# A change to a kernel

A Trainium2 kernel in raw Bass. Each change is traced through the code before it is run; then its result is given, and at the end why.

## The inputs

From the reference program:

~~~python
D_MODEL = 1024
BATCH = 1
SEQ = 256
DEPTH = 1
HEAD_DIM = 64
ROT_DIM = HEAD_DIM // 4
ROPE_THETA = 500000.0
N_HEADS_A = 8
MOBA_BLOCK = 256
MOBA_TOPK = 3
MOBA_CHUNK = 64
DIL_PAIRS = ((128, 1), (512, 4), (2048, 16))
HEADS_PER_GROUP_B = 4
N_HEADS_B = HEADS_PER_GROUP_B * len(DIL_PAIRS)
WIDTH_A = N_HEADS_A * HEAD_DIM
WIDTH_B = N_HEADS_B * HEAD_DIM
WIDTH_B_OUT = HEADS_PER_GROUP_B * HEAD_DIM
IN_COLS = 3 * WIDTH_A + 3 * WIDTH_B + 2 * D_MODEL
N_EXPERTS = 32
TOP_K = 4
D_FF = D_MODEL
SWIGLU_LIMIT = 7.0
SWIGLU_ALPHA = 1.702
EXPERT_BLOCK = 128
NORM_EPS = 1e-5
kernel_name = "moba_dilated_gated_moe_hybrid"
_drawn_inputs = setup_inputs
def setup_inputs(seed: int = 0) -> dict:
    key = jax.random.key(seed)
    ks = jax.random.split(key, 20)
    f32 = jnp.float32
    nrm = lambda k, shape, s: jax.random.normal(k, shape, f32) * s
    L, D, E, F = DEPTH, D_MODEL, N_EXPERTS, D_FF
    return {
        "x": nrm(ks[0], (BATCH, SEQ, D), 1.0),
        "ln_mix_g": 1.0 + nrm(ks[1], (L, D), 0.02),
        "w_in": nrm(ks[2], (L, D, IN_COLS), D ** -0.5),
        "b_gate_a": nrm(ks[3], (L, D), 0.02),
        "b_gate_b": nrm(ks[4], (L, D), 0.02),
        "w_o_a": nrm(ks[5], (L, WIDTH_A, D), WIDTH_A ** -0.5),
        "w_o_b": nrm(ks[6], (L, WIDTH_B_OUT, D), WIDTH_B_OUT ** -0.5),
        "w_out": nrm(ks[7], (L, D, D), D ** -0.5),
        "ln_ffn_g": 1.0 + nrm(ks[8], (L, D), 0.02),
        "w_router": nrm(ks[9], (L, D, E), D ** -0.5),
        "b_router": nrm(ks[10], (L, E), 0.01),
        "w_gate": nrm(ks[11], (L, E, D, F), D ** -0.5),
        "b_gate": nrm(ks[12], (L, E, F), 0.01),
        "w_up": nrm(ks[13], (L, E, D, F), D ** -0.5),
        "b_up": nrm(ks[14], (L, E, F), 0.01),
        "w_down": nrm(ks[15], (L, E, F, D), F ** -0.5),
        "b_down": nrm(ks[16], (L, E, D), 0.01),
        "ln_final_g": 1.0 + nrm(ks[17], (D,), 0.02),
    }
def setup_inputs(seed=0):
    import zlib
    import numpy as np
    out = dict(_drawn_inputs(seed))
    spreads = {}
    factors = {'b_gate_a': 8.0,
     'b_gate_b': 21.472,
     'b_gate': 23.994,
     'b_up': 34.946,
     'b_down': 22.798,
     'ln_final_g': 23.799,
     'ln_mix_g': 2.675,
     'b_router': 3.093}
    for name, (base, spread) in spreads.items():
        noise = np.random.default_rng([zlib.crc32(name.encode()), seed]).standard_normal(out[name].shape)
        drawn = base * np.exp(spread * noise) if base else spread * noise
        out[name] = __import__('jax').numpy.asarray(drawn.astype(out[name].dtype))
    for name, factor in factors.items():
        out[name] = (out[name] * factor).astype(out[name].dtype)
    return out
~~~

## The kernel

This version passes the check below. Parts that the changes do not touch are left out, as marked.

~~~python
from contextlib import ExitStack
import concourse.bass as bass
from concourse import mybir
P = 128
D = 1024
KT = D // P
SEQ = 256
NB = SEQ // P
HD = 64
HEADS_A = 8
HEADS_G = 4
DILATIONS = (1, 4, 16)
BAND = 128
NG = len(DILATIONS)
WIDTH_A = HEADS_A * HD
WIDTH_B = NG * HEADS_G * HD
QKV = 3 * WIDTH_A + 3 * WIDTH_B
ROT = 16
SCALE = HD ** -0.5
# ... lines 20 to 22 left out
SLOTS = 64
MAX_OVER = SEQ * TOP_K // (SLOTS + 1)
# ... lines 25 to 39 left out
CHUNK = 512
QK_CHUNKS = {0: 0, 1: 4, 3: 8, 4: 12, 5: 16}
V_CHUNKS = {2: (0, 512), 6: (512, 512), 7: (1024, 256)}
# ... lines 43 to 45 left out
QA, KA, QB, KB = 0, 4, 8, 14
C_ID, C_TRI, C_ONE, C_IOTA, C_EID, C_COS, C_SIN, C_PAIR = 0, 128, 256, 384, 448, 449, 481, 513
N_CONST = 577
MASK_A = [(0, 128), (128, 256)]
MASK_B = [(384, 384), (768, 768)]
N_MASK = 1536
def shape_constants():
# ... lines 53 to 61 left out
    half = ROT // 2
    inv = np.float32(500000.0) ** (-np.arange(half, dtype=np.float32) / np.float32(half))
# ... lines 64 to 69 left out
    for b in range(NB):
        keys = P * (b + 1)
        back = (row + P * b) - np.arange(keys)[None, :]
        at = MASK_A[b][0]
        m[:, at:at + keys][back >= 0] = 0.0
        for g, dil in enumerate(DILATIONS):
            at = MASK_B[b][0] + g * keys
            m[:, at:at + keys][(back >= 0) & (back % dil == 0) & (back <= dil * BAND)] = 0.0
    return c, m
def layer(nc, x, ln_mix_g, w_in, b_gate_a, b_gate_b, w_o_a, w_o_b, w_out, ln_ffn_g, w_router, b_router,
# ... lines 80 to 85 left out
    with ctx:
        wg_at = nc.sbuf_base + (-nc.sbuf_base) % 32
        wg = sb("wg", [P, KT, D])
        wu = sb("wu", [P, KT, D])
        wd = sb("wd", [P, KT, D])
        slots = [wu[:, 0:4, :], wu[:, 4:8, :], wd[:, 0:4, :], wd[:, 4:8, :]]
        slots = [s.rearrange("p a f -> p (a f)").rearrange("p (k c) -> p k c", c=CHUNK) for s in slots]
        w_hi = nc.alloc_sbuf_tensor_at("w_hi", [P, 2, KT, CHUNK], F32R, offset=wg_at)
        w_lo = nc.alloc_sbuf_tensor_at("w_lo", [P, 4, KT, CHUNK], F32R, offset=wg_at + KT * D * 4)
        woa = wu[:, 0:4, :]
        wob = wu[:, 4:6, :]
        wo_hi, wo_lo = [t[:, 0:2].rearrange("p s k c -> p (s k c)").rearrange("p (k n) -> p k n", n=D) for t in (w_hi, w_lo)]
# ... lines 98 to 101 left out
        h_t = sb("h_t", [P, KT, SEQ])
        h_lo = nc.alloc_sbuf_tensor_at("h_lo", [P, NB, KT, P], F32R, offset=xn_at)
        h_hi = nc.alloc_sbuf_tensor_at("h_hi", [P, NB, KT, P], F32R, offset=xn_at + NB * D * 4)
        o_hi, o_lo = [t[:].rearrange("p b k t -> p (b k t)").rearrange("p (k t) -> p k t", t=SEQ) for t in (h_hi, h_lo)]
        attn = sb("attn", [P, 20 * SEQ + N_MASK])
        qk_t = attn[:, 0:20 * SEQ].rearrange("p (k t) -> p k t", t=SEQ)
        msk = attn[:, 20 * SEQ:20 * SEQ + N_MASK]
        mix_t = qk_t[:, 0:8, :]
        gates_at = nc.sbuf_base + (-nc.sbuf_base) % 32
        gates = sb("gates", [P, 2, KT, SEQ])
        o_t = sb("o_t", [P, 6, SEQ])
# ... lines 113 to 123 left out
        p_t = [work[:, 3072:3840], work[:, 3840:4608]]
# ... lines 125 to 132 left out
        w_rt = sb("w_rt", [P, KT, E])
        b_rt = sb("b_rt", [P, E])
        stat = sb("stat", [P, 64])
        ring = [attn[:, 8 * SEQ:24 * SEQ].rearrange("p (k c) -> p k c", c=D), slot_wv]
        ring += [t[:, 4 * j:4 * j + 4, :] for t in (wg, wu) for j in range(2)]
        ring += [slot_gt, wd[:, 0:4, :], wd[:, 4:8, :], slot_xh]
        y_out, g_fin = ring[0][:, 0:NB, :], ring[8][:, 0, :]
        def every_fourth(ap, r):
            return ap[:, :].rearrange("p (c r) -> p r c", r=RUN)[:, r, :]
        x_rows, g_act, sig = work[:, 1792:2304], v_tok[:, 1, 768:1280], attn[:, 24 * SEQ:26 * SEQ]
        a_rows = nc.alloc_sbuf_tensor_at("a_rows", [P, 512], F32, offset=rows_at)[:]
        u_act = a_rows
        y_bufs = [attn[:, 0:D], attn[:, D:2 * D]]
        b_dn = [y_bufs[1][0:E, 512 * h:512 * h + 512] for h in range(2)]
        x_g = o_t[:, 3:5, :].rearrange("p a t -> p (a t)").rearrange("p (k c) -> p k c", c=SLOTS)
        a_t = o_t[:, 0:2, :].rearrange("p a t -> p (a t)").rearrange("p (k c) -> p k c", c=SLOTS)
        sel_t = o_t[:, 2, :]
        sel = work[:, 0:128].rearrange("p (b c) -> p b c", c=SLOTS)
        pick_bias = nc.alloc_sbuf_tensor_at("pick_bias", [P, 2 * SLOTS], F32R, offset=work_at + 128 * 4)
        bias_hi = nc.alloc_sbuf_tensor_at("bias_hi", [P, 2, 512], F32R, offset=gates_at)
        sel_p = work[:, 1536:1792].rearrange("p (b c) -> p b c", c=2 * SLOTS)
        iota_o = work[:, 256:320]
        pick = [work[:, at:at + 128].rearrange("p (k e) -> p k e", e=E) for at in (384, 512)]
        pick_p = work[:, 640:768].rearrange("p (k e) -> p k e", e=E)
        logits = work[:, 768:832].rearrange("p (b e) -> p b e", e=E)
        chosen = work[:, 832:896].rearrange("p (b e) -> p b e", e=E)
        prob = work[:, 896:960].rearrange("p (b e) -> p b e", e=E)
        pos = work[:, 960:1024].rearrange("p (b e) -> p b e", e=E)
        prob_t = work[0:E, 1024:1280]
        tab = work[0:E, 1280:1344]
        offs = work[:, 1344:1360]
        top_v = work[:, 1400:1416]
        top_f = work[:, 1416:1424]
        top_e = work[:, 1424:1432]
        top_i = sb("top_i", [P, NB, 8], U32)
        over_i = sb("over_i", [1, 20], I32)
# ... lines 169 to 175 stand in the diff
        iota = cst[:, C_IOTA:C_IOTA + 64]
        pairs_id = cst[:, C_PAIR:C_PAIR + 64].rearrange("p (h e) -> p h e", e=E)
        ld_x = [sem(f"ld_x{b}") for b in range(NB)]
        ld_mix, ld_cst, ld_msk, ld_rows, ld_small = sem("ld_mix"), sem("ld_cst"), sem("ld_msk"), sem("ld_rows"), sem("ld_small")
        ld_first = [sem(f"ld_first{q}") for q in range(PARTS)]
        ld_chunk = [sem(f"ld_chunk{s}") for s in range(4)]
        ld_wo, ld_wout, ld_gfin, ld_bdn = sem("ld_wo"), sem("ld_wout"), sem("ld_gfin"), sem("ld_bdn")
        ld_ring = [sem(f"ld_ring{s}") for s in range(RING)]
        wo_used = sem("wo_used")
        o_hi_ready, o_lo_ready = sem("o_hi_ready"), sem("o_lo_ready")
        oproj_done, wout_done = sem("oproj_done"), sem("wout_done")
        sq_act = sem("sq_act")
        sq_done, var_ready, rstd_ready, xn_ready = sem("sq_done"), sem("var_ready"), sem("rstd_ready"), sem("xn_ready")
        neg_half = sem("neg_half")
        rows_turned, cols_ready = sem("rows_turned"), sem("cols_ready")
        x_turned, h_ready, h_lo_ready = sem("x_turned"), sem("h_ready"), sem("h_lo_ready")
        hi_ready, lo_ready = sem("hi_ready"), sem("lo_ready")
        proj_done, proj_read = sem("proj_done"), sem("proj_read")
        rot_step, rotated = sem("rot_step"), sem("rotated")
        qk_turned, qk_ready = sem("qk_turned"), sem("qk_ready")
        scored, soft_step, row_max, exp_done, probs_ready = sem("scored"), sem("soft_step"), sem("row_max"), sem("exp_done"), sem("probs_ready")
        p_turned, p_ready = sem("p_turned"), sem("p_ready")
        pv_done, o_ready = sem("pv_done"), sem("o_ready")
        gate_done, gate_read = sem("gate_done"), sem("gate_read")
        gates_ready = sem("gates_ready")
        mix_step, mix_ready = sem("mix_step"), sem("mix_ready")
        res_ready = sem("res_ready")
        ld_bias, bias_hi_ready, bias_lo_ready = sem("ld_bias"), sem("bias_hi_ready"), sem("bias_lo_ready")
        logit_done, rt_step = sem("logit_done"), sem("rt_step")
        rt_exp_in, rt_exp = sem("rt_exp_in"), sem("rt_exp")
        chosen_ready, prob_ready = sem("chosen_ready"), sem("prob_ready")
# ... lines 207 to 226 left out
        units += [("b", 2 * q + j, b) for q in range(HEADS_G // 2) for b in range(NB) for j in range(2)]
        N_UNITS = len(units)
# ... lines 229 to 233 left out
        def unit_blocks(u):
            kind, h, b = units[u]
            if kind == "a":
                return [(0, 0, 0, HD * h, True, True), (1, 128, 0, HD * h, True, False),
                        (1, 256, 1, HD * h, False, True)]
            last = NG * (b + 1) - 1
            return [(b, P * (g * (b + 1) + kb), kb, WIDTH_A + HD * (HEADS_G * g + h),
                     g == 0 and kb == 0, g * (b + 1) + kb == last) for g in range(NG) for kb in range(b + 1)]
# ... lines 242 to 244 left out
        def width(u):
            return len(unit_blocks(u)) * P
        def parts_after(u):
            return [(GATE_CHUNK0 + 1 + u // 4, q) for q in ((0,), (1,), (2, 3), ())[u % 4]]
        n_soft = [sum(len(unit_rows(v)) for v in range(u)) for u in range(N_UNITS + 1)]
# ... lines 250 to 252 left out
        def _(sp):
            sp.dma_start(xs[:, 0, :], x_v[0]).then_inc(ld_x[0], 16)
            def chunk(c):
                if c >= 4:
                    sp.wait_ge(proj_done, NB * (c - 3))
                n = V_CHUNKS[c][1] if c in V_CHUNKS else CHUNK
                sp.dma_start(slots[c % 4][:, :, 0:n], win_v[:, :, CHUNK_COL[c]:CHUNK_COL[c] + n])\
                  .then_inc(ld_chunk[c % 4], 16)
            def piece(n, e):
                m, j = n % PIECES // 2, n % 2
                sp.dma_start(ring[n % RING][:], expert_v[m][e, j]).then_inc(ld_ring[n % RING], 16)
            sp.dma_start(cst[:], consts).then_inc(ld_cst, 16)
            for q in range(PARTS):
                sp.dma_start(slots[0][:, 2 * q:2 * q + 2, :], win_v[:, 2 * q:2 * q + 2, 0:CHUNK]).then_inc(ld_first[q], 16)
            sp.dma_start(xs[:, 1, :], x_v[1]).then_inc(ld_x[1], 16)
            for c in range(1, 4):
                chunk(c)
            for r in range(1, 3):
                sp.dma_start(rows[8 * r:8 * r + 8, :], row_v[r]).then_inc(ld_rows, 16)
            sp.dma_start(rows_f[:], ln_ffn_g[0].rearrange("(j c) -> j c", c=RUN * P)).then_inc(ld_rows, 16)
            chunk(4)
            sp.dma_start(msk, masks).then_inc(ld_msk, 16)
            for part in range(2):
                for h in range(2):
                    at = 2 * E * part + E * h
                    sp.dma_start(bias_raw[at:at + E, 0, :], b_gate[0][:, 512 * h:512 * h + 512]).then_inc(ld_bias, 16)
                    sp.dma_start(bias_raw[at:at + E, 1, :], b_up[0][:, 512 * h:512 * h + 512]).then_inc(ld_bias, 16)
            sp.dma_start(w_rt[:].rearrange("p (j r) e -> p j r e", r=RUN), w_router[0].rearrange("(j p r) e -> p j r e", p=P, r=RUN))\
              .then_inc(ld_small, 16)
            sp.dma_start(b_rt[:], b_router.broadcast_to([P, E])).then_inc(ld_small, 16)
            for c in range(5, N_CHUNKS):
                chunk(c)
            sp.wait_ge(gate_done, 8)
            sp.dma_start(woa, w_o_a[0].rearrange("(k p) n -> p k n", p=P)).then_inc(ld_wo, 16)
            sp.dma_start(wob, w_o_b[0].rearrange("(k p) n -> p k n", p=P)).then_inc(ld_wo, 16)
            for h in range(2):
# ... lines 289 to 295 stand in the diff
            piece(1, 0)
            sp.wait_ge(oproj_done, KT)
            for n in range(2, 6):
                piece(n, 0)
            sp.wait_ge(mix_ready, KT)
            piece(6, 1)
            for h in range(2):
                sp.wait_ge(wo_used, h + 1)
                piece(7 + h, 1)
            for h in range(2):
                sp.dma_start(b_dn[h], b_down[0][:, 512 * h:512 * h + 512]).then_inc(ld_bdn, 16)
            sp.wait_ge(logit_done, NB)
            piece(9, 1)
            for n in range(RING, E * PIECES):
                sp.wait_ge(pieces_used, n - RING + 1)
                piece(n, n // PIECES)
            sp.wait_ge(pieces_used, E * PIECES - 3)
            sp.dma_start(g_fin, ln_final_g.rearrange("(a d) -> a d", a=1).broadcast_to([P, D])).then_inc(ld_gfin, 16)
            sp.wait_ge(over_ready, 1)
            count = sp.value_load(over_i[0:1, 16:17], min_val=0, max_val=MAX_OVER)
            with sp.If(count > 0):
                with sp.Fori(0, count) as k:
                    e = sp.value_load(over_i[0:1, bass.ds(k, 1)], min_val=0, max_val=E - 1)
                    for q in range(PIECES):
                        sp.wait_ge(pieces_used, (k + E - 1) * PIECES + q + 1)
                        piece(E * PIECES + q, e)
            for b in range(NB):
                for h in range(2):
                    sp.wait_ge(fin_ready, 2 * b + h + 1)
                    sp.dma_start(out_v[b][:, 512 * h:512 * h + 512], y_out[:, b, 512 * h:512 * h + 512]).then_inc(stored, 16)
            sp.wait_ge(stored, 32 * NB)
# ... lines 327 to 335 left out
        def _(act):
            act.dma_start(rows[0:8, :], row_v[0]).then_inc(ld_mix, 16)
            def split_hi(c, q):
                n = V_CHUNKS[c][1] if c in V_CHUNKS else CHUNK
                act.activation(w_hi[:, c % 2, 2 * q:2 * q + 2, 0:n], slots[c % 4][:, 2 * q:2 * q + 2, 0:n], ACT.Copy)\
                   .then_inc(hi_ready, 1)
            def chunk_loaded(c):
                if c == N_CHUNKS:
                    act.wait_ge(ld_wo, 32)
                else:
                    act.wait_ge(ld_chunk[c % 4], 16 * (c // 4 + (c % 4 > 0)))
            def split_hi_chunk(c):
                chunk_loaded(c)
                for q in range(PARTS):
                    split_hi(c, q)
            for q in range(PARTS):
                act.wait_ge(ld_first[q], 16)
                split_hi(0, q)
            act.wait_ge(ld_x[1], 16)
            act.activation(work[:, 1024:2048], xs[:, 1, :], ACT.Square, accum_out=stat[:, 1:2]).then_inc(sq_act, 1)
            split_hi_chunk(1)
            qk_seen = 0
            for c in range(8):
                for b in range(NB):
                    act.wait_ge(proj_done, NB * c + b + 1)
                    if c in QK_CHUNKS:
                        if qk_seen >= 2:
                            act.wait_ge(qk_turned, qk_seen - 1)
                        act.activation(stage[b], ps[:, PROJ[c % 2][b], :], ACT.Copy).then_inc(proj_read, 1)
                        qk_seen += 1
                    else:
                        at, n = V_CHUNKS[c]
                        act.activation(v_tok[:, b, at:at + n], ps[:, PROJ[c % 2][b], 0:n], ACT.Copy).then_inc(proj_read, 1)
                if c + 2 <= GATE_CHUNK0:
# ... lines 370 to 376 stand in the diff
                    s = n_soft[u] + n
                    act.wait_ge(row_max, s + 1)
                    act.activation(probs[u % 2][:, at:at + w], masked[u % 2][:, at:at + w], ACT.Exp,
                                   bias=stat[:, 20 + (s % 4):21 + (s % 4)], scale=SCALE,
# ... lines 381 to 387 stand in the diff
            act.wait_ge(cols_ready, 2)
            act.wait_ge(bias_lo_ready, 1)
            tiles_out = 0
            for u in range(N_UNITS):
                if u >= 2:
                    act.wait_ge(p_turned, u - 1)
                exps(u)
                evac_gate(u)
                for c, q in parts_after(u):
                    if q == 0:
                        chunk_loaded(c)
                        act.wait_ge(gate_done, 4 * (c - GATE_CHUNK0 - 1))
                    split_hi(c, q)
                while tiles_out < len(tile_end) and 2 * tile_end[tiles_out] + 2 <= u - 1:
                    evac_o(tiles_out)
                    tiles_out += 1
            def split_o(t0, t1):
                act.wait_ge(o_ready, t1)
                act.activation(o_hi[:, t0:t1, :], o_t[:, t0:t1, :], ACT.Copy).then_inc(o_hi_ready, 1)
            act.wait_ge(gate_done, 16)
            split_o(0, 5)
            split_hi(N_CHUNKS + 1, 0)
            split_hi(N_CHUNKS + 1, 1)
            evac_o(5)
            split_o(5, 6)
            act.wait_ge(gate_read, 16)
            for v in (gates[:, :, 0:2, :], gates[:, :, 2:KT, :]):
                act.activation(v, v, ACT.Sigmoid).then_inc(gates_ready, 1)
            for b in range(NB):
                act.wait_ge(rt_exp_in, b + 1)
# ... lines 418 to 422 left out
            def turned_selection(pairs, bank=DN):
                act.wait_ge(sel_turned, pairs)
                act.activation(sel_t, ps[:, bank, 0:SEQ], ACT.Copy).then_inc(sel_t_ready, 1)
            def gathered_out(n):
                act.wait_ge(gathered, n + 1)
                act.activation(x_rows, ps[:, X, :], ACT.Copy).then_inc(x_rows_ready, 1)
            def turned_activation(n):
                act.wait_ge(a_turned, n + 1)
                act.activation(a_t.rearrange("p (h j) c -> p j h c", h=2),
                               ps[:, G, :].rearrange("p (j h c) -> p j h c", h=2, c=SLOTS), ACT.Copy)\
                   .then_inc(a_t_ready, 1)
            def item_out(n, side, y_pair):
                act.wait_ge(pieces_used, n * PIECES + 6)
                for h in range(2):
                    act.activation(y_pair[SLOTS * side:SLOTS * side + SLOTS, 512 * h:512 * h + 512],
                                   ps[SLOTS * h:SLOTS * h + SLOTS, DN, :], ACT.Copy).then_inc(y_ready, 1)
# ... lines 439 to 452 left out
            act.activation(prob_t, ps[0:E, DN, 0:SEQ], ACT.Copy).then_inc(prob_t_ready, 1)
# ... lines 454 to 474 left out
        def _(pe):
            def turn(out_ap, in_ap):
                n = in_ap.shape[0]
                return pe.transpose(out_ap, in_ap, ident[0:n, 0:n])
# ... lines 479 to 498 left out
            def lo_by_hi(c, b, bank, n, last=False):
                pe.wait_ge(h_lo_ready, 2 * (b + 1))
                for k in range(KT):
                    mm = pe.matmul(ps[:, bank, 0:n], h_lo[:, b, k, :], w_hi[:, c % 2, k, 0:n],
                                   start=False, stop=(last and k == KT - 1))
                return mm
            def hi_by_lo(c, b, bank, n, last=False):
                for k in range(KT):
                    if k % 2 == 0:
                        pe.wait_ge(lo_ready, PARTS * c + k // 2 + 1)
                    mm = pe.matmul(ps[:, bank, 0:n], h_hi[:, b, k, :], w_lo[:, c % 4, k, 0:n],
                                   start=False, stop=(last and k == KT - 1))
                return mm
            for c in range(8):
                if c == 7:
                    pe.wait_ge(ld_rows, 48)
                    pe.wait_ge(cols_ready, 1)
                    turn(ps[:, 7, 0:24], rows[:])
                    for r in range(RUN):
                        mm = turn(ps[:, 7, 24 + 2 * r:26 + 2 * r], every_fourth(rows_f, r))
                    mm.then_inc(rows_turned, 1)
                n = V_CHUNKS[c][1] if c in V_CHUNKS else CHUNK
                for b in range(NB):
                    bank = PROJ[c % 2][b]
                    if c == 0 and b == 0:
                        turn_input(0)
                    if c >= 2:
                        pe.wait_ge(proj_read, NB * (c - 2) + b + 1)
                    for k in range(KT):
                        if k % 4 == 0:
                            pe.wait_ge(h_ready, 2 * b + k // 4 + 1)
                        if k % 2 == 0:
                            pe.wait_ge(hi_ready, PARTS * c + k // 2 + 1)
                        pe.matmul(ps[:, bank, 0:n], h_hi[:, b, k, :], w_hi[:, c % 2, k, 0:n], start=(k == 0), stop=False)
                    if b == 0:
                        lo_by_hi(c, b, bank, n)
                        if c == 0:
                            turn_input(1)
                        mm = hi_by_lo(c, b, bank, n, last=True)
                    else:
                        hi_by_lo(c, b, bank, n)
                        mm = lo_by_hi(c, b, bank, n, last=True)
# ... lines 541 to 567 stand in the diff
                if t % 4 == 0:
                    pe.wait_ge(hi_ready, PARTS * (c + 1))
                    pe.wait_ge(lo_ready, PARTS * (c + 1))
                if t >= 2:
                    pe.wait_ge(gate_read, t - 1)
# ... lines 573 to 586 stand in the diff
                mm.then_inc(p_turned, 1)
            def weigh_values(q):
                t = unit_out(2 * q)[0]
                pe.wait_ge(p_ready, 2 * q + 2)
                if t >= 2:
                    pe.wait_ge(o_ready, t - 1)
                for n in range(len(unit_blocks(2 * q))):
# ... lines 594 to 613 stand in the diff
                    pe.matmul(ps[:, MIX[m % 4], columns], wo_hi[:, k, P * m:P * m + P], o_hi[:, k, :],
                              start=(k == tiles[0]), stop=False)
                    pe.matmul(ps[:, MIX[m % 4], columns], wo_hi[:, k, P * m:P * m + P], o_lo[:, k, :], start=False, stop=False)
                    mm = pe.matmul(ps[:, MIX[m % 4], columns], wo_lo[:, k, P * m:P * m + P], o_hi[:, k, :],
# ... lines 618 to 625 stand in the diff
            pe.wait_ge(lo_ready, PARTS * (N_CHUNKS + 1))
            pe.wait_ge(o_lo_ready, 1)
            mixer_a(0)
            for m in range(KT):
                if m == 1:
                    pe.wait_ge(o_ready, 6)
                if m + 1 < KT:
                    mixer_a(m + 1)
                if m == 0:
                    pe.wait_ge(lo_ready, PARTS * (N_CHUNKS + 1) + 2)
                    pe.wait_ge(o_lo_ready, 2)
                mixer_product(m, range(4, 6), slice(SEQ, 2 * SEQ)).then_inc(oproj_done, 1)
            pe.wait_ge(ld_wout, 32)
            def out_product(b, h, ks=range(KT)):
                for k in ks:
                    if b == 0 and h == 0:
                        pe.wait_ge(mix_ready, k + 1)
                    mm = pe.matmul(ps[:, 2 + 2 * b + h, :], mix_t[:, k, P * b:P * b + P],
                                   wo[:, k, 512 * h:512 * h + 512], start=(k == 0), stop=(k == KT - 1))
                    if (b, h) == (1, 1) and k % 4 == 3:
                        mm.then_inc(wo_used, 1)
                if k == KT - 1 and (b, h) != (1, 1):
                    mm.then_inc(wout_done, 1)
            def turn_residual(b, h):
                pe.wait_ge(res_ready, 2 * b + h + 1)
                if b == 1:
                    pe.wait_ge(h_ready, 4 + h + 1)
                for k in range(4):
                    mm = turn(ps[:, 6 + h, P * k:P * k + P], every_fourth(xs[:, b, 512 * h:512 * h + 512], k))
                mm.then_inc(x_turned, 1)
            def logits_of(b, ks=range(KT)):
                for k in ks:
                    if k % 4 == 0:
                        pe.wait_ge(h_ready, 4 + 2 * b + k // 4 + 1)
                    mm = pe.matmul(ps[:, b, 0:E], h_t[:, k, P * b:P * b + P], w_rt[:, k, :],
                                   start=(k == 0), stop=(k == KT - 1))
                if k == KT - 1:
                    mm.then_inc(logit_done, 1)
            low, high = range(0, 4), range(4, KT)
# ... lines 665 to 677 left out
            out_product(1, 1, range(6, KT))
            logits_of(0, range(0, 4))
            turn_residual(1, 1)
            logits_of(0, range(4, KT))
# ... lines 682 to 690 left out
            def gather(n):
                pe.wait_ge(sel_ready, n + 1)
                for b in range(NB):
                    for h in range(2):
                        mm = pe.matmul(ps[SLOTS * h:SLOTS * h + SLOTS, X, :], sel[:, b, :],
                                       xs[:, b, 512 * h:512 * h + 512], start=(b == 0), stop=(b == NB - 1),
                                       skip_group_check=True)
# ... lines 698 to 708 left out
            def product(m, e, bank, lhs, bias=True, again=None):
                if bias:
                    if m == 0:
                        pe.wait_ge(pick_ready, e + 1)
                    pe.matmul(ps[:, bank, :], pick_bias[:], bias_tab[:, m, :], start=True, stop=False, skip_group_check=True)
                    if m == 0:
                        pe.wait_ge(xg_ready, e + 1)
                for j in range(2):
                    n = (E if again is not None else e) * PIECES + 2 * m + j
                    pe.wait_ge(ld_ring[n % RING], (n // RING + 1 if again is None else again + (n // RING + 1)) * 16)
                    for r in range(RUN):
                        k = RUN * j + r
                        for h in range(2):
                            mm = pe.matmul(ps[SLOTS * h:SLOTS * h + SLOTS, bank, :], lhs[:, k, :],
                                           ring[n % RING][:, r, 512 * h:512 * h + 512],
                                           start=(k == 0 and not bias), stop=(k == KT - 1), skip_group_check=True)
# ... lines 725 to 734 left out
            def combine(pairs, slots, y_pair, bs=range(NB)):
                pe.wait_ge(sel_t_ready, pairs)
                for b in bs:
                    for h in range(2):
                        mm = pe.matmul(ps[:, Y + 2 * b + h, :], sel_t[0:slots, P * b:P * b + P],
                                       y_pair[0:slots, 512 * h:512 * h + 512], start=False, stop=False,
                                       skip_group_check=True)
# ... lines 742 to 751 left out
            def pair(i, first=False, last=False):
                for side in range(2):
# ... lines 754 to 772 left out
                    elif side == 1:
# ... lines 774 to 776 left out
                    if side == 0 and first:
                        pe.wait_ge(ld_bdn, 32)
                        for b in range(NB):
                            for h in range(2):
                                pe.matmul(ps[:, Y + 2 * b + h, :], prob_t[:, P * b:P * b + P],
                                          b_dn[h], start=True, stop=False, skip_group_check=True)
# ... lines 783 to 802 left out
        def _(dve):
# ... lines 804 to 821 left out
            def input_out(b):
                for h in range(2):
                    dve.wait_ge(x_turned, 2 * b + h + 1)
                    dve.tensor_tensor(h_hi[:, b, 4 * h:4 * h + 4, :],
                                      ps[:, 2 + 2 * b + h, :].rearrange("p (k t) -> p k t", t=P),
                                      spread(cols[:, 4 * h:4 * h + 4], (4, P)), ALU.mult).then_inc(h_ready, 1)
                for h in range(2):
                    dve.wait_ge(h_ready, 2 * b + h + 1)
                    for k in range(4 * h, 4 * h + 4):
                        ins = dve.scalar_tensor_tensor(h_lo[:, b, k, :], ps[:, 2 + 2 * b + h, P * (k % 4):P * (k % 4) + P],
                                                       cols[:, k:k + 1], h_hi[:, b, k, :], ALU.mult, ALU.subtract)
                    ins.then_inc(h_lo_ready, 1)
            def split_lo(c, q):
                n = V_CHUNKS[c][1] if c in V_CHUNKS else CHUNK
                dve.wait_ge(hi_ready, PARTS * c + q + 1)
                dve.tensor_tensor(w_lo[:, c % 4, 2 * q:2 * q + 2, 0:n], slots[c % 4][:, 2 * q:2 * q + 2, 0:n],
                                  w_hi[:, c % 2, 2 * q:2 * q + 2, 0:n], ALU.subtract).then_inc(lo_ready, 1)
# ... lines 839 to 850 left out
            def qk_out(c):
                nonlocal turned_out
                t0 = QK_CHUNKS[c]
                for b in range(NB):
                    dve.wait_ge(qk_turned, turned_out + 1)
                    dve.tensor_copy(qk_t[:, t0:t0 + 4, P * b:P * b + P],
                                    ps[:, 2 + b, :].rearrange("p (k t) -> p k t", t=P)).then_inc(qk_ready, 1)
                    turned_out += 1
            for c in range(8):
                for q in range(PARTS):
                    split_lo(c + 1, q)
                if c == 7:
                    dve.wait_ge(rows_turned, 2)
                    dve.tensor_copy(cols[:, 0:24], ps[:, 7, 0:24])
                    dve.tensor_copy(cols[:, 24:32].rearrange("p (j r) -> p r j", r=RUN),
                                    ps[:, 7, 24:32].rearrange("p (r j) -> p r j", r=RUN)).then_inc(cols_ready, 1)
                if c in QK_CHUNKS:
                    for b in range(NB):
                        dve.wait_ge(proj_read, NB * c + b + 1)
                        s = stage[b].rearrange("p (h d) -> p h d", d=HD)
                        ra = rot_a.rearrange("p (h d) -> p h d", d=ROT)
                        rb = rot_b.rearrange("p (h d) -> p h d", d=ROT)
                        cos = cst[:, C_COS + ROT * b:C_COS + ROT * b + ROT].rearrange("p (a d) -> p a d", a=1)
                        sin = cst[:, C_SIN + ROT * b:C_SIN + ROT * b + ROT].rearrange("p (a d) -> p a d", a=1)
                        if steps:
                            dve.wait_ge(rotated, seen)
                        dve.tensor_tensor(ra, s[:, :, 0:ROT], cos.broadcast_to([P, 8, ROT]), ALU.mult).then_inc(rot_step, 1)
                        dve.tensor_tensor(rb[:, :, 0:8], s[:, :, 8:16], sin[:, :, 0:8].broadcast_to([P, 8, 8]), ALU.mult)\
                           .then_inc(rot_step, 1)
                        dve.tensor_tensor(rb[:, :, 8:16], s[:, :, 0:8], sin[:, :, 8:16].broadcast_to([P, 8, 8]), ALU.mult)\
                           .then_inc(rot_step, 1)
                        steps += 3
                        dve.wait_ge(rot_step, steps)
                        dve.tensor_tensor(s[:, :, 0:ROT], ra, rb, ALU.add).then_inc(rotated, 1)
                        seen += 1
                if c >= 1 and (c - 1) in QK_CHUNKS:
                    qk_out(c - 1)
            dve.wait_ge(ld_msk, 16)
            dve.wait_ge(qk_turned, 10)
# ... lines 890 to 900 stand in the diff
                                             1.0, HIDE, ALU.add, ALU.max, stat[:, 28 + n:29 + n]).then_inc(soft_step, 1)
                    soft_steps += 1
                    dve.wait_ge(soft_step, soft_steps)
                    if s >= 4:
                        dve.wait_ge(exp_done, s - 3)
                    dve.tensor_scalar(stat[:, 20 + (s % 4):21 + (s % 4)], stat[:, 28 + n:29 + n], -SCALE, None, ALU.mult)\
                       .then_inc(row_max, 1)
            def divide(u):
                nonlocal soft_steps
                for n, (b, at, w, _m) in enumerate(unit_rows(u)):
                    s = n_soft[u] + n
                    dve.wait_ge(exp_done, s + 1)
                    dve.reciprocal(stat[:, 34 + (s % 4):35 + (s % 4)], stat[:, 24 + (s % 4):25 + (s % 4)]).then_inc(soft_step, 1)
                    soft_steps += 1
                    dve.wait_ge(soft_step, soft_steps)
# ... lines 916 to 935 stand in the diff
            def split_o(n, t0, t1):
                dve.wait_ge(o_hi_ready, n)
                dve.tensor_tensor(o_lo[:, t0:t1, :], o_t[:, t0:t1, :], o_hi[:, t0:t1, :], ALU.subtract)\
                   .then_inc(o_lo_ready, 1)
            dve.wait_ge(gate_done, 16)
            split_o(1, 0, 5)
            split_lo(N_CHUNKS + 1, 0)
            split_lo(N_CHUNKS + 1, 1)
            split_o(2, 5, 6)
            for m in range(KT):
                dve.wait_ge(gates_ready, 1 if m < 2 else 2)
                dve.wait_ge(oproj_done, m + 1)
                ta, tb = work[:, 512 * (m % 2):512 * (m % 2) + 256], work[:, 512 * (m % 2) + 256:512 * (m % 2) + 512]
                dve.tensor_tensor(ta, ps[:, MIX[m % 4], 0:SEQ], gates[:, 0, m, :], ALU.mult).then_inc(mix_step, 1)
                dve.tensor_tensor(tb, ps[:, MIX[m % 4], SEQ:2 * SEQ], gates[:, 1, m, :], ALU.mult).then_inc(mix_step, 1)
                dve.wait_ge(mix_step, 2 * m + 2)
                dve.tensor_tensor(mix_t[:, m, :], ta, tb, ALU.add).then_inc(mix_ready, 1)
            dve.wait_ge(mix_ready, KT)
            rt = 0
            def step(ins):
                nonlocal rt
                rt += 1
                ins.then_inc(rt_step, 1)
                dve.wait_ge(rt_step, rt)
            def residual(b, h):
                q = slice(512 * h, 512 * h + 512)
                if (b, h) == (1, 1):
                    dve.wait_ge(wo_used, 2)
                else:
                    dve.wait_ge(wout_done, 2 * b + h + 1)
                dve.tensor_tensor(xs[:, b, q], xs[:, b, q], ps[:, 2 + 2 * b + h, :], ALU.add).then_inc(res_ready, 1)
                dve.wait_ge(res_ready, 2 * b + h + 1)
            def squares(b, h):
# ... lines 969 to 1033 left out
            def select_p(steps, side, e, slot_ids=iota_b):
                half = sel_p[:, :, SLOTS * side:SLOTS * side + SLOTS]
                dve.tensor_tensor(half, slot_ids, at_expert(pos, e), ALU.is_equal).then_inc(selp_step, 1)
                dve.wait_ge(selp_step, steps)
                return dve.tensor_tensor(half, half, at_expert(prob, e), ALU.mult)
# ... lines 1039 to 1119 left out
            for n in range(2 * NB):
                b, h = divmod(n, 2)
                half = xs[:, b, 512 * h:512 * h + 512]
                dve.wait_ge(combined, (count + E // 2) * 4 - (2 * NB - 1 - n))
                dve.tensor_tensor(half, half, ps[:, Y + n, :], ALU.add).then_inc(res_ready, 1)
# ... lines 1125 to 1138 left out
def kernel(**inputs):
# ... lines 1140 to 1147 left out
    for name, a in given.items():
        arrays[f"in_{name}_dram"] = a
        args.append(nc.dram_tensor(f"in_{name}_dram", a.shape, _mybir.dt.from_np(a.dtype), kind="ExternalInput").ap())
    out = nc.dram_tensor("out_dram", (1, SEQ, D), _mybir.dt.float32, kind="ExternalOutput").ap()
# ... lines 1152 to 1154 left out
~~~

## The check

Each version is built for the chip and then run in the instruction-level simulator with its race detector on. The run must end, and the outputs must be finite and agree with the reference within bounds. A version can fail by a data race, a semaphore race, a deadlock, NaN or inf, wrong values, a read of memory that it has not written, or a refusal by the build. The simulator fills memory that was never written with NaN and refuses most reads of bytes that still belong to an earlier tile. The race detector takes semaphore waits and drains, with what follows from them, as order. Queue order serves between TensorE's matmuls and transposes, except in the row-tile case below; on another engine it does not order a compute instruction's write after an earlier compute instruction's read, whatever the distance. It also counts as data races, when nothing orders them, two engines on one PSUM bank and 32-partition quadrant, reads included; two matmuls from different row tiles of one tiling mode into one bank and quadrant; and two Pool instructions in which different Q7 cores both read or both write the same 16 partitions, the cores being counted from each operand's start partition. A wait on an engine's compute instruction covers its earlier compute instructions. Most reads of SBUF or PSUM bytes last written under another tensor's name are refused, padding included.

## Change 1, to the kernel above

~~~diff
--- before.py
+++ after.py
@@ -169,7 +169,10 @@
         ps = ctx.enter_context(nc.psum_tensor("ps", [P, 8, 512], F32))
         G, U, X, DN, Y = 0, 1, 2, 3, 4
         PROJ = ((0, 1), (4, 5))
-        MIX = (0, 1, 6, 7)
+        MIX = (0, 6, 7, 1)
+        GATE, PV = 0, 1
+        SCORES = ((2, 3), (4, 5), (6, 7), (2, 3), (4, 5), (6, 2), (4, 5), (6, 2))
+        BANKS_OF = (None, None, None, 0, 1, 3, 4, 5)
         ident = cst[:, C_ID:C_ID + P]
         tri = cst[:, C_TRI:C_TRI + P]
         ones = cst[:, C_ONE:C_ONE + P]
@@ -289,7 +292,7 @@
                 sp.wait_ge(gate_done, 12 + 4 * h)
                 sp.dma_start(wo[:, 4 * h:4 * h + 4, :], w_out[0].rearrange("(k p) n -> p k n", p=P)[:, 4 * h:4 * h + 4, :])\
                   .then_inc(ld_wout, 16)
-            sp.wait_ge(scored, N_UNITS)
+            sp.wait_ge(scored, N_UNITS // 2)
             sp.wait_ge(row_max, n_soft[N_UNITS])
             piece(0, 0)
             sp.wait_ge(pv_done, N_UNITS // 2)
@@ -370,7 +373,7 @@
                     split_hi_chunk(c + 2)
             def evac_gate(t):
                 act.wait_ge(gate_done, t + 1)
-                act.activation(gates[:, t // 8, t % 8, :], ps[:, t % 2, 0:SEQ], ACT.Identity,
+                act.activation(gates[:, t // 8, t % 8, :], ps[:, GATE, SEQ * (t % 2):SEQ * (t % 2) + SEQ], ACT.Identity,
                                bias=cols[:, 8 + t:9 + t]).then_inc(gate_read, 1)
             def exps(u):
                 for n, (b, at, w, _m) in enumerate(unit_rows(u)):
@@ -381,7 +384,7 @@
                                    accum_out=stat[:, 24 + (s % 4):25 + (s % 4)]).then_inc(exp_done, 1)
             def evac_o(t):
                 act.wait_ge(pv_done, tile_end[t] + 1)
-                act.activation(o_t[:, t, :], ps[:, 6 + t % 2, 0:SEQ], ACT.Copy).then_inc(o_ready, 1)
+                act.activation(o_t[:, t, :], ps[:, PV, SEQ * (t % 2):SEQ * (t % 2) + SEQ], ACT.Copy).then_inc(o_ready, 1)
             act.wait_ge(ld_bias, 16 * 8)
             act.activation(bias_hi[2 * E:P], bias_raw[2 * E:P], ACT.Copy).then_inc(bias_hi_ready, 1)
             act.activation(bias_tab[0:2 * E], bias_raw[0:2 * E], ACT.Copy).then_inc(bias_hi_ready, 1)
@@ -541,27 +544,31 @@
                     mm.then_inc(proj_done, 1)
                 if c >= 1 and (c - 1) in QK_CHUNKS:
                     turn_qk(c - 1)
-            def scores(u):
+            def score_parts(u):
                 kind, h, b = units[u]
-                base = 2 + 2 * (u % 2)
-                if u >= 2:
-                    pe.wait_ge(p_ready, u - 1)
-                elif u == 1:
-                    pe.wait_ge(proj_read, NB * 8)
+                base = SCORES[u // 2][u % 2]
                 if kind == "a":
                     r = HD * (h % 2)
                     q, k = qk_t[r:r + HD, QA + h // 2, :], qk_t[r:r + HD, KA + h // 2, :]
-                    pe.matmul(ps[:, base, 0:128], q[:, 0:128], k[:, 0:128], start=True, stop=True)
-                    mm = pe.matmul(ps[:, base, 128:384], q[:, 128:256], k[:, 0:256], start=True, stop=True)
-                else:
-                    keys = P * (b + 1)
-                    for g in range(NG):
-                        hh = HEADS_G * g + h
-                        r = HD * (hh % 2)
-                        q, k = qk_t[r:r + HD, QB + hh // 2, :], qk_t[r:r + HD, KB + hh // 2, :]
-                        at = g * keys
-                        mm = pe.matmul(ps[:, base + at // 512, at % 512:at % 512 + keys], q[:, P * b:P * b + P],
-                                       k[:, 0:keys], start=True, stop=True)
+                    return [(ps[:, base, 0:128], q[:, 0:128], k[:, 0:128]),
+                            (ps[:, base, 128:384], q[:, 128:256], k[:, 0:256])]
+                keys = P * (b + 1)
+                parts = []
+                for g in range(NG):
+                    hh = HEADS_G * g + h
+                    r = HD * (hh % 2)
+                    q, k = qk_t[r:r + HD, QB + hh // 2, :], qk_t[r:r + HD, KB + hh // 2, :]
+                    at = g * keys
+                    parts.append((ps[:, base + at // 512, at % 512:at % 512 + keys], q[:, P * b:P * b + P], k[:, 0:keys]))
+                return parts
+            def scores(q):
+                if BANKS_OF[q] is not None:
+                    pe.wait_ge(p_ready, 2 * BANKS_OF[q] + 2)
+                elif q == 1:
+                    pe.wait_ge(proj_read, NB * 8)
+                for even, odd in zip(score_parts(2 * q), score_parts(2 * q + 1)):
+                    for out_ap, lhs, rhs in (even, odd):
+                        mm = pe.matmul(out_ap, lhs, rhs, start=True, stop=True)
                 mm.then_inc(scored, 1)
             def gate_tile(t):
                 c = GATE_CHUNK0 + t // 4
@@ -573,14 +580,15 @@
                 elif t == 0:
                     pe.wait_ge(proj_read, NB * 7)
                 cut = slice(P * (t % 4), P * (t % 4) + P)
+                dst = ps[:, GATE, SEQ * (t % 2):SEQ * (t % 2) + SEQ]
                 for k in range(KT):
-                    pe.matmul(ps[:, t % 2, 0:SEQ], w_hi[:, c % 2, k, cut], h_hi[:, :, k, :], start=(k == 0), stop=False)
-                    pe.matmul(ps[:, t % 2, 0:SEQ], w_hi[:, c % 2, k, cut], h_lo[:, :, k, :], start=False, stop=False)
-                    mm = pe.matmul(ps[:, t % 2, 0:SEQ], w_lo[:, c % 4, k, cut], h_hi[:, :, k, :],
-                                   start=False, stop=(k == KT - 1))
+                    pe.matmul(dst, w_hi[:, c % 2, k, cut], h_hi[:, :, k, :], start=(k == 0), stop=False, skip_group_check=True)
+                    pe.matmul(dst, w_hi[:, c % 2, k, cut], h_lo[:, :, k, :], start=False, stop=False, skip_group_check=True)
+                    mm = pe.matmul(dst, w_lo[:, c % 4, k, cut], h_hi[:, :, k, :],
+                                   start=False, stop=(k == KT - 1), skip_group_check=True)
                 mm.then_inc(gate_done, 1)
             def turn_probs(u):
-                base = 2 + 2 * (u % 2)
+                base = SCORES[u // 2][u % 2]
                 pe.wait_ge(probs_ready, n_soft[u + 1])
                 for (_b, at, _k, _v, _f, _l) in unit_blocks(u):
                     mm = turn(ps[:, base + at // 512, at % 512:at % 512 + P], probs[u % 2][:, at:at + P])
@@ -594,20 +602,23 @@
                     for u in (2 * q, 2 * q + 1):
                         (b, at, kb, v, first, last) = unit_blocks(u)[n]
                         half = unit_out(u)[1]
-                        mm = pe.matmul(ps[HD * half:HD * half + HD, 6 + t % 2, P * b:P * b + P],
+                        at_t = SEQ * (t % 2) + P * b
+                        mm = pe.matmul(ps[HD * half:HD * half + HD, PV, at_t:at_t + P],
                                        v_tok[:, kb, v:v + HD], p_t[u % 2][:, at:at + P], start=first, stop=last,
                                        skip_group_check=True)
                 mm.then_inc(pv_done, 1)
             pe.wait_ge(qk_ready, 10)
             pe.wait_ge(cols_ready, 2)
             scores(0)
-            for u in range(N_UNITS):
-                gate_tile(u)
-                if u + 1 < N_UNITS:
-                    scores(u + 1)
-                turn_probs(u)
-                if u >= 2 and u % 2 == 0:
-                    weigh_values(u // 2 - 1)
+            for q in range(N_UNITS // 2):
+                gate_tile(2 * q)
+                if q + 1 < N_UNITS // 2:
+                    scores(q + 1)
+                turn_probs(2 * q)
+                if q >= 1:
+                    weigh_values(q - 1)
+                gate_tile(2 * q + 1)
+                turn_probs(2 * q + 1)
             weigh_values(N_UNITS // 2 - 1)
             def mixer_product(m, tiles, columns):
                 for k in tiles:
@@ -618,8 +629,8 @@
                                    start=False, stop=(k == tiles[-1]))
                 return mm
             def mixer_a(m):
-                if m < 2:
-                    pe.wait_ge(gate_read, 15 + m)
+                if m == 0:
+                    pe.wait_ge(gate_read, 16)
                 elif m >= 4:
                     pe.wait_ge(mix_ready, m - 3)
                 mixer_product(m, range(0, 4), slice(0, SEQ))
@@ -890,11 +901,13 @@
             soft_steps = 0
             def row_maxima(u):
                 nonlocal soft_steps
-                base = 2 + 2 * (u % 2)
-                flat = ps[:, base:base + 2, :].rearrange("p a c -> p (a c)")
-                dve.wait_ge(scored, u + 1)
+                base = SCORES[u // 2][u % 2]
+                flat = ps[:, base:base + -(-width(u) // 512), :].rearrange("p a c -> p (a c)")
+                dve.wait_ge(scored, u // 2 + 1)
                 if u >= 2:
                     dve.wait_ge(exp_done, n_soft[u - 1])
+                if u >= 1:
+                    dve.wait_ge(row_max, n_soft[u])
                 for n, (b, at, w, mk) in enumerate(unit_rows(u)):
                     s = n_soft[u] + n
                     dve.tensor_tensor_reduce(masked[u % 2][:, at:at + w], flat[:, at:at + w], msk[:, mk:mk + w],
@@ -916,20 +929,21 @@
                     pr = probs[u % 2][:, at:at + w]
                     dve.tensor_scalar(pr, pr, stat[:, 34 + (s % 4):35 + (s % 4)], None, ALU.mult).then_inc(probs_ready, 1)
             def probs_out(u):
-                base = 2 + 2 * (u % 2)
+                base = SCORES[u // 2][u % 2]
                 w = width(u)
                 dve.wait_ge(p_turned, u + 1)
                 if u >= 2:
                     dve.wait_ge(pv_done, u // 2)
-                dve.tensor_copy(p_t[u % 2][:, 0:w], ps[:, base:base + 2, :].rearrange("p a c -> p (a c)")[:, 0:w])\
+                dve.tensor_copy(p_t[u % 2][:, 0:w], ps[:, base:base + -(-w // 512), :].rearrange("p a c -> p (a c)")[:, 0:w])\
                    .then_inc(p_ready, 1)
             dve.wait_ge(bias_hi_ready, 1)
             dve.tensor_tensor(bias_tab[2 * E:P], bias_raw[2 * E:P], bias_hi[2 * E:P], ALU.subtract).then_inc(bias_lo_ready, 1)
             row_maxima(0)
+            row_maxima(1)
             for u in range(N_UNITS):
                 divide(u)
-                if u + 1 < N_UNITS:
-                    row_maxima(u + 1)
+                if u + 2 < N_UNITS:
+                    row_maxima(u + 2)
                 for c, q in parts_after(u):
                     split_lo(c, q)
                 probs_out(u)
~~~

### Trace

1. The hunks, in order.
- Constants: MIX becomes (0, 6, 7, 1); GATE = bank 0, PV = bank 1; the SCORES bank table and BANKS_OF are new.
- SP: the wait on scored drops to N_UNITS // 2.
- ACT evac_gate: reads bank 0, columns SEQ*(t%2) onward, instead of bank t%2.
- ACT evac_o: reads bank 1, half t%2, instead of bank 6 + t%2.
- PE scores: one call per pair q; the matmuls of units 2q and 2q+1 are interleaved; waits come from BANKS_OF; one scored increment per pair.
- PE gate_tile: dst is half t%2 of bank 0.
- PE turn_probs: base comes from SCORES.
- PE weigh_values: writes bank 1 at SEQ*(t%2) + P*b.
- PE main loop: now runs over pairs.
- PE mixer_a: only m == 0 waits, on gate_read 16.
- DVE row_maxima: new base and width, waits scored u//2 + 1, adds a row_max wait.
- DVE probs_out: new base and width; the loop runs row_maxima two units ahead.

2. Unit count. ACT runs `evac_gate(u)` for u in range(N_UNITS) and later waits `gate_read, 16`, so N_UNITS = 16. The printed "b" list has 2*2*2 = 8 units, which leaves 8 "a" units. Widths: a = 384; b with b=0 = 384 (units 8, 9, 12, 13); b with b=1 = 768 (units 10, 11, 14, 15). scored now ends at 8, which matches the SP wait `N_UNITS // 2` = 8, and the DVE wait u//2 + 1 peaks at 8.

3. Bank 0, the gate tiles. The writer is `dst = ps[:, GATE, SEQ * (t % 2):SEQ * (t % 2) + SEQ]`, all 128 partitions. The reader is the activation on `ps[:, GATE, SEQ * (t % 2):...]`, also 128 partitions. The waits in gate_tile are unchanged: `if t >= 2: pe.wait_ge(gate_read, t - 1)` and `elif t == 0: pe.wait_ge(proj_read, NB * 7)`.
- t = 0: PE writes columns 0:256, and gate_done reaches 1.
- ACT evac_gate(0): waits `gate_done, 1` and reads columns 0:256 of bank 0, then gate_read reaches 1.
- t = 1: PE writes columns 256:512 of bank 0. Neither branch applies, so there is no gate_read wait.
- t = 2: waits gate_read >= 1, which covers evac_gate(0) only. evac_gate(1) reads bank 0.
- t = 15: waits gate_read >= 14, which covers tiles 0 to 13. evac_gate(14) reads bank 0.
Formerly tiles t-1 and t sat in different banks. Now they share bank 0 and all four quadrants. The Trainium skill, page PSUM — Partial Sum Buffer, states that a TensorE write and a ScalarE read on one bank and quadrant collide even on disjoint columns. The check counts that as a race. The question: does another wait order evac_gate(t-1) before gate_tile(t)?

4. Test for t = 1. PE order for q = 0: scores(0), gate_tile(0), scores(1), turn_probs(0), gate_tile(1).
- scores(1) waits `proj_read, NB * 8` = 16, ACT work that lies before the unit loop.
- turn_probs(0) waits `probs_ready, n_soft[1]`. That comes from divide(0), which waits on exp_done for the rows of unit 0.
- ACT order at u = 0 is `exps(u)` then `evac_gate(u)`. So this chain covers exps(0) and earlier ACT instructions, and stops just short of evac_gate(0).
- Could DVE have learned more before divide(0)? It ran row_maxima(0) and row_maxima(1). Their waits are scored 1, row_max, soft_step, and `exp_done, s - 3` only for s >= 4. Unit 1 has rows s = 2, 3 if an "a" unit has two rows, as the two matmuls and MASK_A suggest; unit_rows is left out. Any such wait could reach only exp_done 1, which is still unit 0.
- hi_ready and lo_ready are waited only at t % 4 == 0, so not at t = 1.
- In the other direction, evac_gate(0) waits gate_done 1 only, so it is not placed after gate_tile(1).
Nothing orders the ScalarE read of ps[:, 0, 0:256] against the 24 matmuls into ps[:, 0, 256:512]. This pair is unordered on every schedule.

5. Later tiles. gate_tile(2) follows turn_probs(1), which covers exps(1) and so evac_gate(0), but not evac_gate(1). gate_tile(2q+1) follows turn_probs(2q), which covers exps(2q) but not evac_gate(2q). The conflict recurs down the loop.

6. Is there an earlier fault? scores(0) writes banks 2 and 3 after `qk_ready, 10`, which covers the qk_out reads of `ps[:, 2 + b, :]`. Unit 0 uses rows 0:64 and unit 1 uses rows 64:128 if consecutive "a" units have consecutive h; that line is left out. The two row tiles go to different banks (2, 3), so they do not meet. gate_tile(0) waits proj_read 14, which covers the reads of banks 0 and 1 for c = 6. scores(1) into banks 4 and 5 waits proj_read 16, which covers c = 7. Each output stays within 512 columns and the operands are as before, so no build refusal shows in the printed lines.

7. Score banks, briefly.
- q=2 uses (6, 7) with no wait. Bank 7 was read by the DVE cols copy, covered by `cols_ready, 2`.
- q=3 uses (2, 3) after p_ready 2. q=4 uses (4, 5) after p_ready 4.
- q=5: unit 10 takes banks 6 and 7, unit 11 takes 2 and 3. The wait is p_ready 8, covering units up to 7.
- q=6 waits p_ready 10 (units 8, 9 in banks 4, 5). q=7 waits p_ready 12 (units 10, 11).
- For wide units, g=2 gives at = 512, so bank base+1, columns 0:256. Even units write 6, 7 and odd units write 2, 3, which are disjoint.

8. Deadlock? scores(4) is issued in trip q=3 after gate_tile(6) and needs p_ready 4, i.e. probs_out(3). Before that DVE needs row_maxima(5) (scored 3, issued) and p_turned 4 and pv_done 1 (both issued in trip 1). scores(5) in trip 4 needs probs_out(7), which needs row_maxima(9) (scored 5, issued in trip 3), p_turned 8 and pv_done 3, all from trip 3. The cycle does not close. weigh_values(0) in trip 1 needs probs_out(1), behind row_maxima(3) with scored 2, which is satisfied.

9. Bank 1. weigh_values waits `o_ready, t - 1` for t >= 2, which covers tile t-2. evac_o(t-1) now reads the same bank, so the shape of step 3 repeats. The exact pairs depend on tile_end and unit_out, which are left out. Any such conflict comes after gate_tile(1).

10. Mixer. mixer_a(0) writes bank 0 after gate_read 16. Banks 6, 7 and 1 come after `o_lo_ready, 1` and, for m = 3, `o_ready, 6`, so bank 1 is covered. These accesses come last in any case.

11. Weighing. The first fault met is the bank 0 conflict between evac_gate(0) on ScalarE and gate_tile(1) on TensorE. It is certain on every schedule, since no wait chain links the two. The repeats on bank 0 and the possible ones on bank 1 follow it. No printed line suggests a build refusal or a deadlock before it. The forecast is a data race reported as a PSUM bank conflict.

Verdict before the run: it fails with a data race (chance of passing: 3 in 100).

### Result

The version failed with a data race.

~~~text
PsumBankConflict: PSUM bank conflict (core 0): PE WRITE(ps) and the earlier Activation READ(ps) both use PSUM bank 0, partitions 0-31, and nothing orders them: the earlier instruction is Activation instruction #59 and engine PE is only synchronized with Activation instructions through #58.
Prior Instruction I-694 : ACT Activation wait:S[gate_done]>=1 out=[dt.float32@gates_set:[[4096, 128], [1, 256]]] in=[dt.float32@ps_set:[[4096, 128], [1, 256]], dt.float32@cols_set+8:[[32, 128], [1, 1]], 1, 0] func=ActivationFunctionType.Identity  update:S[gate_read]++1
Current Instruction I-1907 :  PE Matmult out=[dt.float32@ps_set+256:[[4096, 128], [1, 256]]] in=[dt.float32r@h_hi_52_set:[[2048, 128], [1024, 2], [1, 128]], dt.float32r@w_hi_49_set+128:[[8192, 128], [1, 128]]] start_tensor_calc=True stop_tensor_calc=False tile_size=(128, 128) tile_position=(0, 0) 
~~~

## Trying a fix

Step 4 found this: Activation #59 is evac_gate(0), reading bank 0; PE's matmul at ps+256 opens gate_tile(1), synchronized only through #58. A repair needs the previous tile's evacuation awaited: gate_read t. Step 9's bank 1 slip needs o_ready t likewise.

~~~diff
--- before.py
+++ after.py
@@ -576,6 +576,6 @@
                     pe.wait_ge(hi_ready, PARTS * (c + 1))
                     pe.wait_ge(lo_ready, PARTS * (c + 1))
-                if t >= 2:
-                    pe.wait_ge(gate_read, t - 1)
+                if t >= 1:
+                    pe.wait_ge(gate_read, t)
                 elif t == 0:
                     pe.wait_ge(proj_read, NB * 7)
@@ -597,6 +597,6 @@
                 t = unit_out(2 * q)[0]
                 pe.wait_ge(p_ready, 2 * q + 2)
-                if t >= 2:
-                    pe.wait_ge(o_ready, t - 1)
+                if t >= 1:
+                    pe.wait_ge(o_ready, t)
                 for n in range(len(unit_blocks(2 * q))):
                     for u in (2 * q, 2 * q + 1):
~~~

Each tile now starts after the preceding tile left the shared bank. A fault in the left-out lines or the two-ahead softmax could still surface, but a pass is much likelier. Chance of passing: 87 in 100.

The patched version passed the check.

The run confirms that the reported conflict is gone and met no deadlock or second race on the paths it executed; it was not run on a chip. The `gate_read, t` wait cures the fault, and it gives up the overlap of `gate_tile(t)` with `evac_gate(t - 1)`.

The text before the patch was wrong that bank 1 needs `o_ready, t`. By the printed loops, ACT issues `evac_o(t - 1)` at the latest at the end of trip u = 2 * tile_end[t - 1] + 3. The first `weigh_values` of tile t follows `turn_probs(2 * tile_end[t - 1] + 4)`, whose `probs_ready` wait covers the exps of the next ACT trip and so that evacuation. The `o_ready` hunk therefore adds no order there. This takes the pairs of one tile as consecutive and the last tile as begun before the last pair; `unit_out` and `tile_end` are left out. The `o_ready` hunk was not tested alone, and its deadlock argument guessed at the left-out `tile_end`.

## Why change 1 failed

The deciding rule stands in the message and in the Trainium skill, page PSUM — Partial Sum Buffer: two engines on one bank and quadrant collide even on disjoint columns. A chip would raise the collision error and could read wrong gates whenever the two overlap (not run).

Before the change the same `gate_read, t - 1` wait sufficed, because tiles t-1 and t used different banks: it covers tile t-2, then the last tile read from the bank being written.

The trace in hindsight. The forecast was right, for the right cause. Steps 3 and 4 decided it. One line of step 1 overstates: in `mixer_a` only m == 0 waits on `gate_read`, but `elif m >= 4` still waits on `mix_ready, m - 3`. This does not touch the fault. Step 4 rested on the left-out `unit_rows`, step 6 on the left-out order of the "a" units, step 9 on `tile_end` and `unit_out`. The failing run settles that the build accepted the kernel and that no earlier fault was met. Step 9 looked only at the `o_ready, t - 1` wait when it said that the shape of step 3 repeats; it missed the `probs_ready` wait in `turn_probs`, which by the printed loops already orders `evac_o(t - 1)` before the first `weigh_values` of tile t. No run tests bank 1 with the old wait alone. Its pass bears out steps 8 and 10, that the loop does not deadlock and the mixer's banks are covered.

To carry over. When a double buffer over two PSUM banks is packed into two column halves of one bank, a writer's wait on tile t-2 no longer suffices by itself: check that the matmuls of tile t are ordered after the other engine's read of tile t-1, including the early trips where no wait branch applies.
